# A change to a kernel

A Trainium2 kernel in raw Bass. Each change is traced through the code before it is run; then its result is given, and at the end why.

## The inputs

From the reference program:

~~~python
D_MODEL = 1024
BATCH = 1
SEQ = 256
DEPTH = 1
HG_HEADS = 4
HG_DK = 128
HG_DV = 128
HG_KEY_WIDTH = HG_HEADS * HG_DK
HG_WIDTH = HG_HEADS * HG_DV
HG_CHUNK = 64
MB_HEADS = 8
MB_DH = 64
MB_WIDTH = MB_HEADS * MB_DH
MB_BLOCK = 256
MB_TOPK = 3
MB_QCHUNK = 16
REL_BUCKETS = 32
REL_MAX_DIST = 128
N_GROUPS = 4
EXPERTS_PER_GROUP = 8
N_EXPERTS = N_GROUPS * EXPERTS_PER_GROUP
TOP_K = 2
EXPERT_HIDDEN = 512
MOE_BLOCK = 128
DN_ALPHA = (2.0 * DEPTH) ** 0.25
DN_BETA = (8.0 * DEPTH) ** -0.25
NORM_EPS = 1e-5
IN_SIZES = (HG_KEY_WIDTH, HG_KEY_WIDTH, HG_WIDTH, HG_WIDTH, MB_WIDTH, MB_WIDTH, MB_WIDTH, D_MODEL, D_MODEL)
IN_COLS = sum(IN_SIZES)
DEPTH_2 = 2
FOX_HEADS = 8
FOX_HEAD_DIM = 64
DIFF_HEADS = 4
DIFF_HEAD_DIM = 64
DIFF_V_DIM = 2 * DIFF_HEAD_DIM
FOX_WIDTH = FOX_HEADS * FOX_HEAD_DIM
DIFF_WIDTH = DIFF_HEADS * DIFF_V_DIM
MIX_WIDTH = FOX_WIDTH + DIFF_WIDTH
D_FF = 2816
Q_BLOCK = 128
ROPE_THETA = 10000.0
FFN_RES_WEIGHT = 0.5
IN_COLS_2 = int(sum(IN_SPLITS))
def setup_inputs(seed=0):
    out = dict(first_inputs(seed))
    for name, value in second_inputs(seed + 1).items():
        if name != "x":
            out[name + "_2"] = value
    return out
def setup_inputs(seed=0):
    import zlib
    import numpy as np
    out = dict(_drawn_inputs(seed))
    spreads = {}
    factors = {'lb_logits': 3.875,
     'hg_norm_g': 2.798,
     'rel_bias': 3.114,
     'b_group': 4.058,
     'b_expert': 4.35,
     'ffn1_norm_2': 4.287,
     'lambda_q1_2': 4.528,
     'diff_subln_2': 17.005,
     'ffn2_norm_2': 5.815,
     'final_norm_2': 7.493,
     'mix_norm_2': 2.973,
     'lambda_q2_2': 3.714,
     'lambda_k2_2': 3.305}
    for name, (base, spread) in spreads.items():
        noise = np.random.default_rng([zlib.crc32(name.encode()), seed]).standard_normal(out[name].shape)
        drawn = base * np.exp(spread * noise) if base else spread * noise
        out[name] = __import__('jax').numpy.asarray(drawn.astype(out[name].dtype))
    for name, factor in factors.items():
        out[name] = (out[name] * factor).astype(out[name].dtype)
    return out
~~~

## The kernel

This version passes the check below. Parts that the changes do not touch are left out, as marked.

~~~python
import math
from contextlib import ExitStack
import numpy as np
import concourse.bass as bass
from concourse import mybir
F32 = mybir.dt.float32
F32R = mybir.dt.float32r
I32 = mybir.dt.int32
ALU = mybir.AluOpType
ACT = mybir.ActivationFunctionType
AX = mybir.AxisListType
P = 128
T = 256
TT = T // P
D = 1024
KB = D // P
# ... lines 17 to 19 left out
MB_HEADS = 8
DH = 64
BUCKETS = 32
# ... lines 23 to 25 left out
EXPERTS = GROUPS * PER_GROUP
ROUTED = GROUPS + EXPERTS
TOP_K = 2
LAYERS = 2
D_FF = 2816
# ... lines 31 to 34 left out
PER_SLOT = 24
SLOT = PER_SLOT * P
RING = 8
# ... lines 38 to 41 left out
V_SLOTS = 4
T_BLOCKS = 36
FIRST_SLOTS = 16 + 6
EXPERT_SLOTS = 4
MOE_SLOTS = EXPERTS * EXPERT_SLOTS
MIX_AT = CHUNKS
# ... lines 48 to 54 stand in the diff
LAYER_UNITS = 12
# ... lines 56 to 62 stand in the diff
LAYER_PARAMS = {"ffn1": 8, "mix": 8, "ffn2": 8, "subln": 1, "lam": 4}
ROWS = {"b_router": ROUTED, "forget": LAYERS * 8}
def offsets(widths):
    at, out = 0, {}
# ... lines 67 to 80 left out
class Chain:
# ... lines 82 to 87 left out
    def mark(self, instruction):
        instruction.then_inc(self.sem, 1)
        self.n += 1
    def wait(self):
        self.eng.wait_ge(self.sem, self.n)
# ... lines 93 to 97 left out
def program(nc, x_in, first_w, moe_w, layer_w, consts_in, late_in, iota_in, params_in, rows_in, b_v_in, out):
    ctx = ExitStack()
    with ctx:
        def sb(name, shape, dt=F32):
            return ctx.enter_context(nc.sbuf_tensor(name, shape, dt))
        def overlaid(name, shape, before, parts, after):
            with nc.sbuf_tensor(name, shape, F32) as first:
# ... lines 105 to 111 left out
        def S(name):
            if name not in sems:
                sems[name] = ctx.enter_context(nc.semaphore(name))
            return sems[name]
# ... lines 116 to 124 left out
        ring, w_hi, w_lo = overlaid("ring", [P, RING, SLOT], 2 * SLOT,
                                    {"w_hi": (2, SLOT), "w_lo": (2, SLOT)}, 2 * SLOT)
        x_t = sb("x_t", [P, KB, T])
        h_t = sb("h_t", [P, KB, T])
        sq = sb("sq", [P, KB, T])
        stat = sb("stat", [P, 4, T])
        vtok = sb("vtok", [P, TT, D])
# ... lines 132 to 138 stand in the diff
        ffs = sb("ffs", [P, 6, TT, 8])
        band = sb("band", [P, 8, SUB])
        decays = sb("decays", [P, 2, 4 * NSUB])
        AREA = 14336
        SPLIT = 2 * (KB + 2) * T
        area, h_hi, h_lo, hid_hi, hid_lo = overlaid(
            "area", [P, AREA], AREA - SPLIT,
            {"h_hi": (KB, T), "h_lo": (KB, T), "hid_hi": (2, T), "hid_lo": (2, T)}, 0)
        def carve(sizes, limit=AREA):
            at, got = 0, {}
            for name, shape in sizes.items():
                n = math.prod(shape)
                v = area[:, at:at + n]
                if len(shape) > 1:
                    names = "abcd"[:len(shape)]
                    v = v.rearrange(f"p ({' '.join(names)}) -> p {' '.join(names)}", **dict(zip(names, shape)))
                got[name] = v
                at += n
            assert at <= limit, at
            return got
# ... lines 159 to 162 left out
        b_v = gates[0:1, 0:4, :].rearrange("p a t -> p (a t)")
        band_p = probs[:, :, :, :].rearrange("p (r c) j t -> p r (c j) t", r=2)
        kdec = sq[:, :, :].rearrange("p (r h) t -> p r h t", r=2)
# ... lines 166 to 179 stand in the diff
                       "hid": (2, T), "late": (late_n,)}, AREA - SPLIT)
        qk, od, ncum, rotated = three["qk"], three["od"], three["ncum"], three["rot"]
        scratch = nc.dram_tensor("bias_rows_dram", [8, 2 * T], F32, kind="Internal").ap()
        copies = nc.dram_tensor("bias_copies_dram", [P, MB_HEADS * 2 * T], F32, kind="Internal").ap()
        ps = [ctx.enter_context(nc.psum_tensor(f"bank{i}", [P, 512], F32)) for i in range(8)]
        ring_full = [S(f"ring_full{i}") for i in range(RING)]
        def const(name, parts=P):
            at, n = c_at[name]
            return consts[0:parts, at:at + n]
# ... lines 189 to 200 left out
        def halves(bank):
            return ps[bank][:, :].rearrange("p (a t) -> p a t", a=2)
        def settled(eng):
            eng.sem_inc(S("waits_passed"), 1)
        layer_full = [S(f"layer_full{i}") for i in range(len(RAW))]
        ones, ident = const("ones"), const("ident")
        block = ctx.enter_context(nc.Block())
        @block.sync
        def _(sp):
            def fill(n, src):
                sp.dma_start(ring[:, n % RING, :], src).then_inc(ring_full[n % RING], 16)
            def slot_of(w, at):
                return w[bass.ds(at, 1)].rearrange("a p n -> (a p) n")
            sp.dma_start(x_t[:], x_in).then_inc(S("x_loaded"), 16)
            for n in range(FIRST_SLOTS + 2 * EXPERT_SLOTS):
                if n == 1:
                    sp.dma_start(params[:], params_in).then_inc(S("params_loaded"), 16)
                    sp.dma_start(rows[:], rows_in).then_inc(S("rows_loaded"), 16)
                    sp.dma_start(b_v, b_v_in).then_inc(S("b_v_loaded"), 16)
                    sp.dma_start(consts[:], consts_in).then_inc(S("consts_loaded"), 16)
                if n >= RING and n < FIRST_SLOTS + RING - LAG:
                    sp.wait_ge(S("slot_used"), n - RING + LAG + 1)
                elif n >= RING:
                    sp.wait_ge(S("logits_done"), 1)
                fill(n, first_w[n] if n < FIRST_SLOTS else moe_w[n - FIRST_SLOTS])
# ... lines 226 to 239 stand in the diff
            for i, place in enumerate(RAW):
                sp.dma_start(ring[:, place, :], layer_w[i]).then_inc(layer_full[i], 16)
            with sp.Fori(0, LAYERS * LAYER_SLOTS // len(RAW) - 1) as g:
                for i, place in enumerate(RAW):
                    sp.wait_ge(S("lo_ready"), 2 * len(RAW) * g + 2 * i + 2)
                    sp.dma_start(ring[:, place, :], slot_of(layer_w, len(RAW) * (g + 1) + i))\
                        .then_inc(layer_full[i], 16)
            sp.wait_ge(S("h_made"), KB * (3 * LAYERS + 1))
            sp.dma_start(out, h_t[:]).then_inc(S("stored"), 16)
            sp.wait_ge(S("stored"), 16)
        @block.gpsimd
        def _(pool):
# ... lines 252 to 258 left out
            rows_of = MB_HEADS * 2 * T
# ... lines 260 to 264 left out
            def attention(kind, s0, o0):
                scores, outs = attention_units(kind)
                ends = [last for last, _ in outs]
                for s, (what, c) in enumerate(scores):
# ... lines 269 to 275 left out
                    elif c % 2 == 0:
                        own.mark(n)
                    else:
                        own(n)
                        a, b = probs[:, s % 4, :, :], probs[:, (s - 1) % 4, :, :]
                        pool.tensor_tensor(a, a, b, ALU.add).then_inc(S("probs_ready"), 1)
# ... lines 282 to 288 stand in the diff
            with pool.Fori(0, LAYERS) as layer:
                def norm_lo(norm):
                    for b in range(KB):
                        pool.wait_ge(S("h_hi_ready"), 3 * KB * layer + KB * (norm - 1) + b + 1)
                        settled(pool)
# ... lines 294 to 306 left out
        def _(pe):
            def arrived(n, more=0):
                pe.wait_ge(ring_full[n % RING], 16 * (n // RING + 1) + 16 * more)
                return n % RING
# ... lines 311 to 319 left out
            def half(bank, i, parts=P):
                return ps[bank][0:parts, i * T:(i + 1) * T]
            def column_sums(bank, src, told, n):
                for b in range(KB):
                    if b % 2 == 0:
                        pe.wait_ge(S(told), PAIRS * (n - 1) + b // 2 + 1)
# ... lines 326 to 379 left out
            def out_product(n0, first, src):
                for j in range(KB):
# ... lines 382 to 384 left out
                    if j % 2:
                        last.then_inc(S("wide_done"), 1)
# ... lines 387 to 407 left out
            for u, (what, b) in enumerate(projection_units()):
# ... lines 409 to 415 left out
                if what == "t":
                    for side in range(2):
                        first = (b + side) * KB + (V_SLOTS * PER_SLOT if b >= 12 else 0)
# ... lines 419 to 480 left out
            assigned = routing[:, 0:TT * EXPERTS].rearrange("p (j e) -> p j e", j=TT)
            strict = const("tri_strict")
            pe.matmul(ps[3][:, 0:EXPERTS], strict, assigned[:, 0, :], start=True, stop=True)
            pe.matmul(ps[3][:, EXPERTS:2 * EXPERTS], ones, assigned[:, 0, :], start=True, stop=False)
            pe.matmul(ps[3][:, EXPERTS:2 * EXPERTS], strict, assigned[:, 1, :], start=False, stop=True)
            pe.matmul(ps[3][0:EXPERTS, P:2 * P], assigned[:, 0, :], ones, start=True, stop=False)
            pe.matmul(ps[3][0:EXPERTS, P:2 * P], assigned[:, 1, :], ones, start=False, stop=True)\
# ... lines 488 to 564 stand in the diff
                column_sums(0, sq, "sq_ready", 2 + value)
            def product(out_ap, a_hi, a_lo, b_hi, b_lo, start, stop, **flags):
                first = pe.matmul(out_ap, a_hi, b_hi, start=start, stop=False, **flags)
                pe.matmul(out_ap, a_hi, b_lo, start=False, stop=False, **flags)
                return first, pe.matmul(out_ap, a_lo, b_hi, start=False, stop=stop, **flags)
# ... lines 570 to 572 left out
            with pe.Fori(0, LAYERS) as layer:
# ... lines 574 to 585 left out
                def swiglu(at, f, norm):
                    def gate_up(c, g=0):
# ... lines 588 to 590 left out
                        for side, k in sorted(order, key=lambda n: n[1]) if c == 0 else order:
                            if c == 0 and side == 0:
                                norm_block(norm, k)
                            m0, m = weight_product(half(c % 4, side), at + c, (side * KB + k) * P, h_hi[:, k, :],
                                                   h_lo[:, k, :], start=side == k == 0, stop=k == KB - 1,
                                                   skip_group_check=True)
# ... lines 597 to 599 left out
                    def down(c, g=0, first=False, last=False):
                        part_ready(at + c, "B", g)
                        pe.wait_ge(S("hid_made"), 2 * CHUNKS * layer + f * CHUNKS + c + 5 + 8 * g)
                        for j in range(KB):
# ... lines 604 to 606 left out
                            if last and j % 2:
                                m.then_inc(S("wide_done"), 1)
# ... lines 609 to 624 left out
                for u in range(LAYER_UNITS):
                    if u >= 4:
                        pe.wait_ge(S("proj_read"), FIRST_UNITS + LAYER_UNITS * layer + u - 3)
                    if u < V_SLOTS:
                        part_ready(MIX_AT + u, "A")
                        side = (MIX_AT + u) % 2
                        for j in range(TT):
                            tokens = slice(j * P, (j + 1) * P)
# ... lines 633 to 704 left out
        def _(act):
            own = Chain(act, S("act_own"))
            def root(name, value, out_ap, in_ap, told):
                act.wait_ge(S(name), value)
                act.activation(out_ap, in_ap, ACT.Sqrt).then_inc(S(told), 1)
            def squares(waited, value):
                for p in range(PAIRS):
                    act.wait_ge(S(waited), PAIRS * (value - 1) + p + 1)
                    settled(act)
                    pair = slice(2 * p, 2 * p + 2)
                    act.activation(sq[:, pair, :], x_t[:, pair, :], ACT.Square).then_inc(S("sq_ready"), 1)
            def layer_norm(n, b, told):
                squares("centred", n)
                root("var_ready", n, stat[:, 2, :], stat[:, 1, :], "std_ready")
                for k in range(KB):
                    act.wait_ge(S("scaled"), KB * (n - 1) + k + 1)
                    m = act.activation(x_t[:, k, :], x_t[:, k, :], ACT.Identity, bias=param(b, k))
                    if k % 2:
                        m.then_inc(S(told), 1)
            def attention(kind, s0, o0, extra=None):
                scores, outs = attention_units(kind)
                for s in range(len(scores) + COPY):
# ... lines 727 to 733 left out
                    for o, (end, _) in enumerate(outs):
                        if end == s - COPY:
# ... lines 736 to 738 left out
                            act.copy(probs_t[:, o % 2, :, :], halves(2 + o % 2)).then_inc(S("turned_copied"), 1)
# ... lines 740 to 742 left out
            act.activation(lbs[:, 4:12], lbs[:, 4:12], ACT.Exp).then_inc(S("lb_exp"), 1)
# ... lines 744 to 779 left out
            second = routing[:, 960:960 + TT]
            act.activation(second, second, ACT.Exp).then_inc(S("second_exp"), 1)
            act.wait_ge(S("x_tok_done"), 1)
            for j in range(TT):
# ... lines 784 to 807 stand in the diff
                if first_slot_of is not None:
                    hi_part(first_slot_of, 0, "A")
                root("var_ready", 2 + value, stat[:, 2, :], stat[:, 1, :], "std_ready")
                for b in range(KB if split else 0):
                    act.wait_ge(S("h_made"), KB * (value - 1) + b + 1)
                    settled(act)
                    act.copy(h_hi[:, b, :], h_t[:, b, :]).then_inc(S("h_hi_ready"), 1)
            def hi_part(layer, q, part, more=0, counts=1):
                lo, hi = (0, PART_A * P) if part == "A" else (PART_A * P, SLOT)
                if part == "A":
                    act.wait_ge(layer_full[q % 4], 16 * (LAYER_SLOTS // 4) * layer + 16 * (q // 4 + 1) + 4 * more)
                settled(act)
                act.copy(w_hi[:, q % 2, lo:hi], ring[:, RAW[q % 4], lo:hi]).then_inc(S("hi_ready"), counts)
            def split_step(layer, q, more=0):
                act.wait_ge(S("a_begun"), LAYER_SLOTS * layer + q + 1 + more)
# ... lines 823 to 827 left out
            def swiglu(layer, f):
                at = FFN2_AT * f
                def gate(c, more):
# ... lines 831 to 833 left out
                    act.activation(three["sg"][:, c % 2, :], ps[c % 4][:, 0:T], ACT.Silu).then_inc(S("silu_done"), 1)
# ... lines 835 to 839 left out
            with act.Fori(0, LAYERS) as layer:
# ... lines 841 to 861 left out
                act.activation(lams[:, 2:4], ps[4][:, 256:258], ACT.Exp).then_inc(S("lam_exp"), 1)
# ... lines 863 to 869 left out
                def mixed_hi(waited, value, lo, hi):
                    act.wait_ge(S(waited), value)
                    settled(act)
                    act.copy(h_hi[:, lo:hi, :], h_t[:, lo:hi, :]).then_inc(S("mix_hi_ready"), 1)
# ... lines 874 to 887 left out
        def _(dve):
            own = Chain(dve, S("dve_own"))
            tt, ts, stt = dve.tensor_tensor, dve.tensor_scalar, dve.scalar_tensor_tensor
            def over(a, n, where=1):
                v = a.unsqueeze(where)
                return v.to_broadcast([*v.shape[:where], n, *v.shape[where + 1:]])
            def attention(kind, s0, o0, extra=None):
                scores, outs = attention_units(kind)
                def scores_in(s):
# ... lines 897 to 902 left out
                    for j in range(TT):
                        add = bias[:, h, P * (1 - j):P * (1 - j) + T] if what == "m" else \
# ... lines 905 to 972 left out
            def layer_norm(n, g):
# ... lines 974 to 976 left out
                for p in range(PAIRS):
                    pair = x_t[:, 2 * p:2 * p + 2, :]
# ... lines 979 to 990 left out
            tt(lbs[:, 8:12], l1, lbs[:, 0:4], ALU.subtract).then_inc(S("lb_shifted"), 1)
# ... lines 992 to 997 left out
            ts(lbs[:, 20:24], param("b_in", 12, 4), DH ** -0.5, None, ALU.mult).then_inc(S("lb_ready"), 1)
# ... lines 999 to 1059 left out
            flat = stat[:, :, :].rearrange("p a t -> p (a t)").rearrange("p (h j t) -> p h j t", h=4, j=TT)
# ... lines 1061 to 1078 left out
            own.wait()
            for j in range(KB):
                dve.wait_ge(S("ab_done"), j + 1)
                own(tt(sq[:, j, :], ps[j % 4][:, 0:T], gates[:, j, :], ALU.mult))
                own(tt(stat[:, j % 2, :], ps[j % 4][:, T:2 * T], gates[:, KB + j, :], ALU.mult))
                tt(sq[:, j, :], sq[:, j, :], stat[:, j % 2, :], ALU.add).then_inc(S("mixed_ready"), 1)
            residual(1, ALPHA, 1.0)
            layer_norm(1, "ln1_g")
# ... lines 1087 to 1098 stand in the diff
                own(tt(key, key, over(rev, TT), ALU.mult))
                own(dve.tensor_reduce(rank, key, AX.X, ALU.max))
                own(tt(where, key, over(rank, values.shape[2], 2), ALU.is_equal))
            dve.wait_ge(S("logits_done"), 1)
# ... lines 1103 to 1105 left out
            tt(shifted, lg, over(gmax, GROUPS, 2), ALU.subtract).then_inc(S("group_shifted"), 1)
# ... lines 1107 to 1116 left out
            tt(second, top2, top1, ALU.subtract).then_inc(S("second_shifted"), 1)
            first_of(masked, top2, const("rev_expert"), keyed, e2)
            tt(assigned, e1, e2, ALU.add).then_inc(S("assigned_ready"), 1)
# ... lines 1120 to 1122 left out
            dve.wait_ge(S("second_exp"), 1)
            own(ts(den, second, 1.0, None, ALU.add))
            own(dve.reciprocal(den, den))
            own(tt(w1, pgrp, den, ALU.mult))
# ... lines 1127 to 1185 stand in the diff
            dve.wait_ge(S("late_loaded"), 16)
            def swiglu(layer, f):
                at = FFN2_AT * f
                def hidden(c, more):
                    n = 2 * CHUNKS * layer + CHUNKS * f + c + more
                    hid = three["hid"][:, c % 2, :]
# ... lines 1192 to 1194 left out
                    tt(hid, three["sg"][:, c % 2, :], ps[c % 4][:, T:2 * T], ALU.mult).then_inc(S("hid_whole"), 1)
                    dve.wait_ge(S("hid_whole"), n + 1)
                    settled(dve)
                    dve.tensor_copy(hid_hi[:, c % 2, :], hid).then_inc(S("hid_hi_made"), 1)
# ... lines 1199 to 1207 left out
            with dve.Fori(0, LAYERS) as layer:
                own.mark(dve.tensor_copy(cur[:, 0:l_n], params[:, bass.ds(p_at["layers"][0] + l_n * layer, l_n)]))
                own(dve.tensor_copy(cur[:, l_n:l_n + 2], consts[:, bass.ds(c_at["lam_init"][0] + 2 * layer, 2)]))
# ... lines 1211 to 1223 left out
                stt(ffs[:, 1, :, :], z, -1.0, z, ALU.mult, ALU.min).then_inc(S("forget_shifted"), 1)
                split_step(layer, MIX_AT + 1)
                dve.wait_ge(S("forget_log"), layer + 1)
                stt(ffs[:, 5, :, :], z, 0.0, ffs[:, 4, :, :], ALU.min, ALU.subtract).then_inc(S("log_f_ready"), 1)
                def rope(r):
                    dve.wait_ge(S("rotated"), 4 * layer + r + 1)
                    pair = qk[:, 2 * r:2 * r + 2, :]
# ... lines 1231 to 1233 left out
                    tt(pair, pair, turned, ALU.add).then_inc(S("rope_done"), 1)
# ... lines 1235 to 1240 left out
                ts(ncum[0:8, :], ps[5][0:8, 0:T], -1.0, None, ALU.mult).then_inc(S("ncum_ready"), 1)
# ... lines 1242 to 1267 left out
                own.wait()
# ... lines 1269 to 1278 left out
def constant_tables():
# ... lines 1280 to 1282 left out
    half = BUCKETS // 2
# ... lines 1284 to 1295 left out
    init = [0.8 - 0.6 * math.exp(-0.3 * n) for n in range(LAYERS)]
    tables = {
        "ident": np.eye(P), "ones": np.ones((P, P)), "tri": idx[:, None] <= idx[None, :],
        "tri_strict": idx[:, None] < idx[None, :], "rot": rot, "band": band.reshape(P, -1),
        "blk": (idx // SUB)[:, None] == np.arange(P // SUB)[None, :],
# ... lines 1301 to 1306 stand in the diff
    angle = np.concatenate([t.astype(np.float32)[:, None] * inv[None, :]] * 2, axis=1)
# ... lines 1308 to 1314 stand in the diff
    k, n = w.shape
    return w.reshape(k // P, P, n // P, P).transpose(1, 2, 0, 3)
def flat(*parts):
    return np.concatenate([p.reshape(P, -1) for p in parts], axis=1)
def slots(a, n):
    full = np.zeros((P, n * SLOT), np.float32)
    full[:, :a.shape[1]] = a
    return full.reshape(P, n, SLOT).transpose(1, 0, 2)
# ... lines 1323 to 1331 left out
def layouts(i):
    w, b = i["w_in"][0], i["b_in"][0]
    at = {}
    first = 0
    for name, n in (("q", 512), ("f", 512), ("v", 512), ("g", 512), ("mq", 512), ("mk", 512), ("mv", 512),
                    ("ga", 1024), ("gb", 1024)):
        at[name] = slice(first, first + n)
# ... lines 1339 to 1341 left out
    router = np.concatenate([i["w_group"][0], i["w_expert"][0]], axis=1).reshape(KB, P, ROUTED).transpose(1, 0, 2)
    first_w = np.concatenate([
        slots(flat(*[sub_blocks(w[:, at[n]]) for n in early]), 4),
        token_major(np.concatenate([w[:, at["v"]], w[:, at["mv"]]], axis=1)),
        slots(flat(*[sub_blocks(w[:, at[n]]) for n in later]), 8),
# ... lines 1347 to 1355 stand in the diff
        for first, name in ((0, "ffn1"), (FFN2_AT, "ffn2")):
            gu, down = i[f"{name}_w_gate_up_2"][n], i[f"{name}_w_down_2"][n]
            gate, up = sub_blocks(gu[:, :D_FF]), sub_blocks(gu[:, D_FF:])
            for c in range(CHUNKS):
                layer_w[at_n + first + c] = flat(gate[:, c], up[:, c], down[c * P:(c + 1) * P])
        w2 = i["w_in_2"][n]
# ... lines 1362 to 1383 left out
    consts, late, iota = constant_tables()
# ... lines 1385 to 1400 left out
~~~

## The check

Each version is built for the chip and then run in the instruction-level simulator with its race detector on. The run must end, and the outputs must be finite and agree with the reference within bounds. A version can fail by a data race, a semaphore race, a deadlock, NaN or inf, wrong values, a read of memory that it has not written, or a refusal by the build. The simulator fills memory that was never written with NaN and refuses most reads of bytes that still belong to an earlier tile. The race detector takes semaphore waits and drains, with what follows from them, as order. Queue order serves between TensorE's matmuls and transposes, except in the row-tile case below; on another engine it does not order a compute instruction's write after an earlier compute instruction's read, whatever the distance. It also counts as data races, when nothing orders them, two engines on one PSUM bank and 32-partition quadrant, reads included; two matmuls from different row tiles of one tiling mode into one bank and quadrant; and two Pool instructions in which different Q7 cores both read or both write the same 16 partitions, the cores being counted from each operand's start partition. A wait on an engine's compute instruction covers its earlier compute instructions. Most reads of SBUF or PSUM bytes last written under another tensor's name are refused, padding included.

## Change 1, to the kernel above

~~~diff
--- before.py
+++ after.py
@@ -48,7 +48,9 @@
 FFN2_AT = MIX_AT + V_SLOTS + 8
 LAYER_SLOTS = FFN2_AT + CHUNKS
 LAYER_AT = FIRST_SLOTS + MOE_SLOTS
-WIN = 128
+WIN = 32
+WINDOWS = T // WIN
+GROUP = P // WIN
 ASSIGNED = T * TOP_K
 ROUTER_AT = 8 * P
 FIRST_UNITS = 22
@@ -56,7 +58,7 @@
 LOCAL = T + P
 CONSTS = {"ident": P, "ones": P, "tri": P, "tri_strict": P, "rot": P, "band": SUB * SUB,
           "blk": P // SUB, "rev_group": GROUPS, "rev_expert": EXPERTS, "bucket": T,
-          "lam_init": 2 * LAYERS}
+          "lam_init": 2 * LAYERS, "full": WINDOWS - 1}
 LATE = {"cos": T, "sin": T, "causal": TT * T, "forget": LAYERS * KB * 8}
 PARAMS = {"b_in": T_BLOCKS, "lb": 8, "hg_g": 4, "ln1_g": 8, "ln1_b": 8, "ln2_g": 8, "ln2_b": 8,
           "rel": 8, "final": 8, "layers": LAYERS * 29}
@@ -132,7 +134,7 @@
         probs = sb("probs", [P, 4, TT, T])
         probs_t = sb("probs_t", [P, 2, TT, T])
         small = sb("small", [P, 4, 4, TT])
-        meta = sb("meta", [1, 4 * EXPERTS], I32)
+        meta = sb("meta", [1, 2 * EXPERTS], I32)
         lbs = sb("lbs", [P, 24])
         negb = sb("negb", [P, 4])
         lams = sb("lams", [P, 8])
@@ -166,14 +168,10 @@
         hg_scores = h_t[:, :, :].rearrange("p (h j) t -> p h j t", j=TT)
         wide = h_t[:, :, :].rearrange("p n (d t) -> p n d t", d=SUB)
         bias_row = probs_t[0:8, 0, :, :].rearrange("p a t -> p (a t)")
-        two = carve({"xs": (KB, ASSIGNED + WIN), "ys": (KB, ASSIGNED + WIN), "mixw_t": (ASSIGNED // P, T),
-                     "sg": (4 * WIN,), "hid": (4, WIN)})
-        xs, ys, mixw_t = two["xs"], two["ys"], two["mixw_t"]
-        before_ys = ys.rearrange("p k n -> p (k n)")
-        pick, mixw, mixw_2 = (before_ys[:, TT * ASSIGNED * i:TT * ASSIGNED * (i + 1)]
-                              .rearrange("p (j n) -> p j n", j=TT) for i in range(3))
-        iota = before_ys[:, 3 * TT * ASSIGNED:3 * TT * ASSIGNED + ASSIGNED]
-        ys_tok = area[:, 0:ASSIGNED // P * D].rearrange("p (i n) -> p i n", i=ASSIGNED // P)
+        two = carve({"iota": (WINDOWS * P,), "pick": (TT, WIN), "share": (TT, P), "picked": (2, P), "picked_t": (2, P),
+                     "share_t": (T,), "sg": (P,), "hid": (P,), "hid_t": (P,), "y": (2, P)})
+        iota, pick, share, picked, picked_t, share_t, y = (
+            two[n] for n in ("iota", "pick", "share", "picked", "picked_t", "share_t", "y"))
         routing = probs[:, 0:2, :, :].rearrange("p r a t -> p (r a t)")
         counts_t = probs[0:EXPERTS, 2, :, :].rearrange("p a t -> p (a t)")
         three = carve({"qk": (16, T), "rot": (2, 2, T), "od": (4, T), "ncum": (T,), "sg": (2, T),
@@ -226,14 +224,14 @@
             sp.wait_ge(S("meta_ready"), 1)
             with sp.Fori(0, EXPERTS // 2 - 1) as pair:
                 for half in range(2):
-                    before = sp.value_load(meta[0:1, bass.ds(2 * EXPERTS + 2 * pair + half + 1, 1)],
+                    before = sp.value_load(meta[0:1, bass.ds(EXPERTS + 2 * pair + half + 1, 1)],
                                            min_val=1, max_val=EXPERTS + ASSIGNED // WIN)
                     for i in range(EXPERT_SLOTS):
                         if i == 0:
                             sp.wait_ge(S("down_done"), before)
                         fill(FIRST_SLOTS + EXPERT_SLOTS * half + i,
                              slot_of(moe_w, 2 * EXPERT_SLOTS * (pair + 1) + EXPERT_SLOTS * half + i))
-            before = sp.value_load(meta[0:1, 3 * EXPERTS - 1:3 * EXPERTS], min_val=1,
+            before = sp.value_load(meta[0:1, 2 * EXPERTS - 1:2 * EXPERTS], min_val=1,
                                    max_val=EXPERTS + ASSIGNED // WIN)
             sp.wait_ge(S("down_done"), before)
             settled(sp)
@@ -282,7 +280,8 @@
             attention("moba", 0, 0)
             pool.wait_ge(S("router_in"), PAIRS)
             pool.dma_start(iota, iota_in).then_inc(S("iota_loaded"), 16)
-            pool.memset(xs[:, :, ASSIGNED:], 0.0).then_inc(S("xs_zero"), 1)
+            pool.memset(y, 0.0)
+            pool.memset(share_t, 0.0).then_inc(S("combine_zero"), 1)
             pool.wait_ge(S("x_updates"), 2 * PAIRS)
             pool.dma_start(three["late"], late_in).then_inc(S("late_loaded"), 16)
             own.restart()
@@ -488,77 +487,77 @@
                 .then_inc(S("counts_done"), 1)
             pe.wait_ge(S("counts_ready"), 1)
             few = strict[0:EXPERTS, 0:EXPERTS]
-            pe.matmul(ps[2][:, 128:128 + EXPERTS], counts_t[:, 0:P], few, start=True, stop=True)
             pe.matmul(ps[2][:, 160:160 + EXPERTS], counts_t[:, P:2 * P], ident[0:EXPERTS, 0:EXPERTS],
                       start=True, stop=True)
             pe.matmul(ps[2][:, 192:192 + EXPERTS], counts_t[:, P:2 * P], few, start=True, stop=True)\
                 .then_inc(S("starts_done"), 1)
+            x_tok = vtok
+            def combine(start, told=None):
+                for side in range(2):
+                    for g in range(GROUP):
+                        rows_of = slice(WIN * g, WIN * (g + 1))
+                        m = pe.matmul(half(4 + g, side), y[rows_of, side, :], share_t[rows_of, :],
+                                      start=start and side == 0, stop=True, skip_group_check=True)
+                        if told and side:
+                            m.then_inc(S(told), 1)
+            def expert_weights(n0, at, pair):
+                if at % SLOT < D:
+                    arrived(n0 + at // SLOT, pair)
+                    settled(pe)
+                return ring[:, (n0 + at // SLOT) % RING, at % SLOT:at % SLOT + D]
             pe.wait_ge(S("x_tok_ready"), 1)
-            pe.wait_ge(S("pick_ready"), 1)
-            for k in range(KB):
-                if k >= 4:
-                    pe.wait_ge(S("xs_ready"), k - 3)
-                for j in range(TT):
-                    last = pe.matmul(ps[4 + k % 4][:, :], vtok[:, j, k * P:(k + 1) * P], pick[:, j, :],
-                                     start=j == 0, stop=j == TT - 1)
-                last.then_inc(S("gathered"), 1)
-            pe.wait_ge(S("mixw_ready"), 1)
-            for i in range(ASSIGNED // P):
-                for j in range(TT):
-                    last = pe.transpose(ps[i // 2][:, i % 2 * T + j * P:i % 2 * T + (j + 1) * P],
-                                        mixw[:, j, i * P:(i + 1) * P], ident)
-            last.then_inc(S("mixw_turned"), 1)
-            pe.wait_ge(S("xs_ready"), KB)
-            pe.wait_ge(S("xs_zero"), 1)
-            pe.wait_ge(S("mixw_t_ready"), 1)
+            pe.wait_ge(S("combine_zero"), 1)
+            pe.wait_ge(S("starts_read"), 1)
+            combine(True)
             with pe.Fori(0, EXPERTS // 2) as pair:
                 for odd in range(2):
-                    packed = pe.value_load(meta[0:1, bass.ds(3 * EXPERTS + 2 * pair + odd, 1)], min_val=1,
-                                           max_val=4 * 64 * ASSIGNED + 4 * 63 + T // WIN)
-                    assert EXPERTS + ASSIGNED // WIN < 64 and T // WIN < 4
-                    start, before, passes = packed // 256, packed // 4 % 64, packed % 4
+                    packed = pe.value_load(meta[0:1, bass.ds(2 * pair + odd, 1)], min_val=1,
+                                           max_val=16 * (EXPERTS + ASSIGNED // WIN) + WINDOWS)
+                    before, passes = packed // 16, packed % 16
                     n0 = FIRST_SLOTS + EXPERT_SLOTS * odd
-                    def weight(i):
-                        at = i % PER_SLOT * P
-                        if i % PER_SLOT == 0:
-                            arrived(n0 + i // PER_SLOT, pair)
-                            settled(pe)
-                        return ring[:, (n0 + i // PER_SLOT) % RING, at:at + P]
                     with pe.Fori(0, passes) as w:
-                        at = nc.s_assert_within(start + WIN * w, 0, ASSIGNED,
-                                                skip_runtime_bounds_check_because="it begins at an assigned token")
-                        for m in range(8):
-                            for k in range(KB):
-                                last = pe.matmul(ps[m // 4][:, m % 4 * WIN:(m % 4 + 1) * WIN], weight(m * KB + k),
-                                                 xs[:, k, bass.ds(at, WIN)], start=k == 0, stop=k == KB - 1)
-                            if m % 4 == 3:
-                                last.then_inc(S("up_done"), 1)
+                        pe.wait_ge(S("select_ready"), before + w + 1)
+                        settled(pe)
+                        for j in range(TT):
+                            for g in range(GROUP):
+                                m = pe.matmul(ps[2][WIN * g:WIN * (g + 1), 0:T], pick[:, j, :],
+                                              x_tok[:, j, T * g:T * (g + 1)], start=j == 0, stop=j == TT - 1)
+                        m.then_inc(S("picked_done"), 1)
+                        pe.wait_ge(S("y_ready"), before + w + 1)
+                        pe.wait_ge(S("share_t_ready"), before + w + 1)
+                        settled(pe)
+                        combine(False)
+                        pe.wait_ge(S("picked_ready"), before + w + 1)
+                        settled(pe)
                         for side in range(2):
-                            pe.wait_ge(S("hid_ready"), 2 * before + 2 * w + side + 1)
-                            settled(pe)
-                            for j in range(KB):
-                                for k in range(2):
-                                    last = pe.matmul(ps[2 + j // 4][:, j % 4 * WIN:(j % 4 + 1) * WIN],
-                                                     weight(64 + side * 16 + j * 2 + k), two["hid"][:, 2 * side + k, :],
-                                                     start=side == k == j % 4 == 0, stop=side == k == 1,
-                                                     skip_group_check=True)
-                        last.then_inc(S("down_done"), 1)
+                            m = pe.transpose(ps[1][:, P * (1 + side):P * (2 + side)], picked[:, side, :], ident)
+                        m.then_inc(S("picked_turned"), 1)
+                        for j in range(TT):
+                            m = pe.transpose(ps[2][:, T + j * P:T + (j + 1) * P], share[:, j, :], ident)
+                        m.then_inc(S("share_turned"), 1)
+                        pe.wait_ge(S("picked_t_ready"), before + w + 1)
+                        settled(pe)
+                        for k in range(KB):
+                            weights = expert_weights(n0, k * D, pair)
+                            tokens = picked_t[:, k % 2, k // 2 * WIN:(k // 2 + 1) * WIN]
+                            for g in range(GROUP):
+                                m = pe.matmul(ps[0][WIN * g:WIN * (g + 1), 0:T], tokens, weights[:, T * g:T * (g + 1)],
+                                              start=k == 0, stop=k == KB - 1)
+                        m.then_inc(S("up_done"), 1)
+                        pe.wait_ge(S("hid_ready"), before + w + 1)
+                        settled(pe)
+                        pe.transpose(ps[1][:, 0:P], two["hid"], ident).then_inc(S("hid_turned"), 1)
+                        pe.wait_ge(S("hid_t_ready"), before + w + 1)
+                        settled(pe)
+                        for k in range(4):
+                            weights = expert_weights(n0, (KB + k) * D, pair)
+                            tokens = two["hid_t"][:, k * WIN:(k + 1) * WIN]
+                            for g in range(GROUP):
+                                m = pe.matmul(ps[3][WIN * g:WIN * (g + 1), 0:T], tokens, weights[:, T * g:T * (g + 1)],
+                                              start=k == 0, stop=k == 3)
+                        m.then_inc(S("down_done"), 1)
             pe.wait_ge(S("moe_done"), 1)
-            for i in range(ASSIGNED // P):
-                for k in range(KB):
-                    b = 2 * (i % 2) + k // 4
-                    if i >= 2 and k % 4 == 0:
-                        pe.wait_ge(S("ys_tok_copied"), 2 * (i - 2) + k // 4 + 1)
-                    last = pe.transpose(ps[b][:, k % 4 * P:(k % 4 + 1) * P], ys[:, k, i * P:(i + 1) * P], ident)
-                    if k % 4 == 3:
-                        last.then_inc(S("ys_tok_done"), 1)
-            pe.wait_ge(S("ys_tok_copied"), 2 * (ASSIGNED // P))
-            for k in range(KB):
-                for i in range(ASSIGNED // P):
-                    last = pe.matmul(half(4 + k // 2, k % 2), ys_tok[:, i, k * P:(k + 1) * P], mixw_t[:, i, :],
-                                     start=i == 0, stop=i == ASSIGNED // P - 1)
-                if k % 2:
-                    last.then_inc(S("wide_done"), 1)
+            combine(False, "wide_done")
             column_sums(0, x_t, "x_updates", 2)
             column_sums(1, sq, "sq_ready", 2)
             def norm_sum(value):
@@ -784,24 +783,27 @@
                 for i in range(2):
                     m = act.copy(vtok[:, j, i * 512:(i + 1) * 512], ps[4 + 2 * j + i][:, :])
             m.then_inc(S("x_tok_ready"), 1)
-            for k in range(KB):
-                act.wait_ge(S("gathered"), k + 1)
-                act.copy(xs[:, k, 0:ASSIGNED], ps[4 + k % 4][:, :]).then_inc(S("xs_ready"), 1)
             act.wait_ge(S("meta_ready"), 1)
+            act.sem_inc(S("y_ready"), 1)
+            act.sem_inc(S("share_t_ready"), 1)
             with act.Fori(0, EXPERTS) as e:
-                passes = act.value_load(meta[0:1, bass.ds(EXPERTS + e, 1)], min_val=1, max_val=T // WIN)
-                before = act.value_load(meta[0:1, bass.ds(2 * EXPERTS + e, 1)], min_val=0,
-                                        max_val=EXPERTS + ASSIGNED // WIN)
+                packed = act.value_load(meta[0:1, bass.ds(e, 1)], min_val=1,
+                                        max_val=16 * (EXPERTS + ASSIGNED // WIN) + WINDOWS)
+                before, passes = packed // 16, packed % 16
                 with act.Fori(0, passes) as w:
-                    for side in range(2):
-                        act.wait_ge(S("up_done"), 2 * before + 2 * w + side + 1)
-                        act.activation(two["sg"][:, side * T:(side + 1) * T], ps[side][:, 0:T], ACT.Silu)\
-                            .then_inc(S("moe_silu"), 1)
-            for n in range(2 * (ASSIGNED // P)):
-                act.wait_ge(S("ys_tok_done"), n + 1)
-                i, k = n // 2, n % 2
-                act.copy(ys_tok[:, i, k * 512:(k + 1) * 512], ps[2 * (i % 2) + k][:, :])\
-                    .then_inc(S("ys_tok_copied"), 1)
+                    act.wait_ge(S("picked_done"), before + w + 1)
+                    settled(act)
+                    act.copy(picked, ps[2][:, 0:T].rearrange("p (s n) -> p s n", s=2)).then_inc(S("picked_ready"), 1)
+                    act.wait_ge(S("share_turned"), before + w + 1)
+                    settled(act)
+                    act.copy(share_t, ps[2][:, T:2 * T]).then_inc(S("share_t_ready"), 1)
+                    act.wait_ge(S("up_done"), before + w + 1)
+                    settled(act)
+                    act.activation(two["sg"], ps[0][:, 0:P], ACT.Silu).then_inc(S("moe_silu"), 1)
+                    act.wait_ge(S("down_done"), before + w + 1)
+                    settled(act)
+                    act.copy(y, ps[3][:, 0:T].rearrange("p (s n) -> p s n", s=2)).then_inc(S("y_ready"), 1)
+            act.copy(lbs[:, 0:1], lbs[:, 4:5]).then_inc(S("moe_done"), 1)
             layer_norm(2, "ln2_b", "x_updates")
             def norm(value, split=True, first_slot_of=None):
                 squares("x_updates", 2 + value)
@@ -1087,12 +1089,13 @@
             def table(at, n):
                 return routing[:, at:at + TT * n].rearrange("p (j n) -> p j n", j=TT)
             logits, e1, e2 = table(64, ROUTED), table(192, EXPERTS), table(256, EXPERTS)
-            masked, keyed, pos = table(320, EXPERTS), table(384, EXPERTS), table(448, EXPERTS)
+            masked, keyed, rank_of = table(320, EXPERTS), table(384, EXPERTS), table(448, EXPERTS)
+            shares = table(832, EXPERTS)
             chosen, keyed_g, shifted = table(512, GROUPS), table(544, GROUPS), table(896, GROUPS)
             penalty = table(576, GROUPS)
             gmax, rank, gsum, pgrp = (routing[:, a:a + TT] for a in (608, 610, 612, 614))
             top1, top2, den, w1, w2 = (routing[:, a:a + TT] for a in (616, 618, 620, 622, 624))
-            pos1, pos2, second = (routing[:, a:a + TT] for a in (626, 628, 960))
+            second = routing[:, 960:960 + TT]
             assigned = table(0, EXPERTS)
             def first_of(values, best, rev, key, where):
                 own(tt(key, values, over(best, values.shape[2], 2), ALU.is_equal))
@@ -1127,59 +1130,50 @@
             own(tt(w2, w1, second, ALU.mult))
             dve.wait_ge(S("counts_done"), 1)
             cnt, passes = counts_t[:, 0:P], counts_t[:, P:2 * P]
+            more = counts_t[:, 2 * P:2 * P + WINDOWS - 1]
             own(dve.tensor_copy(cnt, ps[3][0:EXPERTS, P:2 * P]))
-            assert T == 2 * WIN
-            ts(passes, cnt, WIN + 0.5, 1.0, ALU.is_gt, ALU.add).then_inc(S("counts_ready"), 1)
+            own(ts(more, const("full", EXPERTS), cnt[:, 0:1], None, ALU.is_lt))
+            own(dve.tensor_reduce(cnt[:, 1:2], more, AX.X, ALU.add))
+            ts(passes, const("ones", EXPERTS), cnt[:, 1:2], None, ALU.add).then_inc(S("counts_ready"), 1)
+            own(stt(rank_of, ps[3][:, 0:TT * EXPERTS].rearrange("p (j n) -> p j n", j=TT), 1.0, assigned,
+                    ALU.add, ALU.mult))
+            own(tt(shares, e1, over(w1, EXPERTS, 2), ALU.mult))
+            own(tt(keyed, e2, over(w2, EXPERTS, 2), ALU.mult))
+            own(tt(shares, shares, keyed, ALU.add))
             dve.wait_ge(S("starts_done"), 1)
-            own(dve.tensor_copy(routing[0:1, 672:672 + 3 * EXPERTS], ps[2][0:1, 128:128 + 3 * EXPERTS]))
-            starts_f, passes_f, before_f = (routing[0:1, 672 + i * EXPERTS:672 + (i + 1) * EXPERTS] for i in range(3))
-            packed = routing[0:1, 768:768 + EXPERTS]
-            own(stt(packed, starts_f, 64.0, before_f, ALU.mult, ALU.add))
-            own(stt(packed, packed, 4.0, passes_f, ALU.mult, ALU.add))
-            dve.tensor_copy(meta[:], routing[0:1, 672:672 + 4 * EXPERTS]).then_inc(S("meta_ready"), 1)
-            own(dve.tensor_copy(routing[:, 640:672], ps[2][:, 128:160]))
-            own(tt(pos, ps[3][:, 0:TT * EXPERTS].rearrange("p (j n) -> p j n", j=TT),
-                   over(routing[:, 640:672], TT), ALU.add))
-            for e, where in ((e1, pos1), (e2, pos2)):
-                own(tt(keyed, e, pos, ALU.mult))
-                own(dve.tensor_reduce(where, keyed, AX.X, ALU.add))
+            own(dve.tensor_copy(routing[0:1, 704:704 + 2 * EXPERTS], ps[2][0:1, 160:160 + 2 * EXPERTS]))
+            passes_f, before_f = (routing[0:1, 704 + i * EXPERTS:704 + (i + 1) * EXPERTS] for i in range(2))
+            packed_f = routing[0:1, 768:768 + EXPERTS]
+            own.mark(stt(packed_f, before_f, 16.0, passes_f, ALU.mult, ALU.add))
+            own.wait()
+            dve.tensor_copy(meta[0:1, EXPERTS:2 * EXPERTS], before_f).then_inc(S("starts_read"), 1)
+            dve.tensor_copy(meta[0:1, 0:EXPERTS], packed_f).then_inc(S("meta_ready"), 1)
             dve.wait_ge(S("iota_loaded"), 16)
-            for j in range(TT):
-                p1, p2 = pos1[:, j:j + 1], pos2[:, j:j + 1]
-                own(ts(pick[:, j, :], iota, p1, None, ALU.is_equal))
-                m = stt(pick[:, j, :], iota, p2, pick[:, j, :], ALU.is_equal, ALU.add)
-            m.then_inc(S("pick_ready"), 1)
-            for j in range(TT):
-                p1, p2 = pos1[:, j:j + 1], pos2[:, j:j + 1]
-                own(ts(mixw[:, j, :], iota, p1, w1[:, j:j + 1], ALU.is_equal, ALU.mult))
-                own(ts(mixw_2[:, j, :], iota, p2, w2[:, j:j + 1], ALU.is_equal, ALU.mult))
-                m = tt(mixw[:, j, :], mixw[:, j, :], mixw_2[:, j, :], ALU.add)
-            m.then_inc(S("mixw_ready"), 1)
-            dve.wait_ge(S("mixw_turned"), 1)
-            for i in range(2):
-                m = dve.tensor_copy(mixw_t[:, 2 * i:2 * i + 2, :], halves(i))
-            m.then_inc(S("mixw_t_ready"), 1)
-            dve.wait_ge(S("mixw_ready"), 1)
+            dve.wait_ge(S("meta_ready"), 1)
             with dve.Fori(0, EXPERTS) as e:
-                start = dve.value_load(meta[0:1, bass.ds(e, 1)], min_val=0, max_val=ASSIGNED)
-                passes_r = dve.value_load(meta[0:1, bass.ds(EXPERTS + e, 1)], min_val=1, max_val=T // WIN)
-                before = dve.value_load(meta[0:1, bass.ds(2 * EXPERTS + e, 1)], min_val=0,
-                                        max_val=EXPERTS + ASSIGNED // WIN)
+                packed = dve.value_load(meta[0:1, bass.ds(e, 1)], min_val=1,
+                                        max_val=16 * (EXPERTS + ASSIGNED // WIN) + WINDOWS)
+                before, passes_r = packed // 16, packed % 16
                 with dve.Fori(0, passes_r) as w:
-                    at = nc.s_assert_within(start + WIN * w, 0, ASSIGNED,
-                                            skip_runtime_bounds_check_because="it begins at an assigned token")
-                    for side in range(2):
-                        dve.wait_ge(S("moe_silu"), 2 * before + 2 * w + side + 1)
-                        tt(two["hid"][:, 2 * side:2 * side + 2, :],
-                           two["sg"][:, side * T:(side + 1) * T].rearrange("p (k n) -> p k n", k=2),
-                           ps[side][:, T:2 * T].rearrange("p (k n) -> p k n", k=2), ALU.mult)\
-                            .then_inc(S("hid_ready"), 1)
-                    dve.wait_ge(S("down_done"), before + w + 1)
-                    for half in range(2):
-                        m = dve.tensor_copy(ys[:, 4 * half:4 * half + 4, bass.ds(at, WIN)],
-                                            ps[2 + half][:, :].rearrange("p (k n) -> p k n", k=4))
-                    m.then_inc(S("ys_written"), 1)
-            dve.memset(lams[:, 7:8], 0.0).then_inc(S("moe_done"), 1)
+                    first = nc.s_assert_within(w * P, 0, (WINDOWS - 1) * P,
+                                               skip_runtime_bounds_check_because="an expert has at most T tokens")
+                    for j in range(TT):
+                        place = rank_of[:, j, bass.ds(e, 1)]
+                        ts(pick[:, j, :], iota[:, bass.ds(first, WIN)], place, None,
+                           ALU.is_equal)
+                        m = ts(share[:, j, :], iota[:, bass.ds(first, P)], place,
+                               shares[:, j, bass.ds(e, 1)], ALU.is_equal, ALU.mult)
+                    m.then_inc(S("select_ready"), 1)
+                    dve.wait_ge(S("picked_turned"), before + w + 1)
+                    settled(dve)
+                    dve.tensor_copy(picked_t, ps[1][:, P:3 * P].rearrange("p (s n) -> p s n", s=2))\
+                        .then_inc(S("picked_t_ready"), 1)
+                    dve.wait_ge(S("moe_silu"), before + w + 1)
+                    settled(dve)
+                    tt(two["hid"], two["sg"], ps[0][:, P:2 * P], ALU.mult).then_inc(S("hid_ready"), 1)
+                    dve.wait_ge(S("hid_turned"), before + w + 1)
+                    settled(dve)
+                    dve.tensor_copy(two["hid_t"], ps[1][:, 0:P]).then_inc(S("hid_t_ready"), 1)
             residual(2, ALPHA, 1.0)
             layer_norm(2, "ln2_g")
             dve.sem_inc(S("hid_made"), 4)
@@ -1301,6 +1295,7 @@
         "rev_group": np.tile(np.arange(GROUPS, 0, -1), (P, 1)),
         "rev_expert": np.tile(np.arange(EXPERTS, 0, -1), (P, 1)),
         "bucket": np.concatenate([by_distance, np.zeros((P - BUCKETS, T))]),
+        "full": np.tile(WIN * np.arange(1, WINDOWS) + 0.5, (P, 1)),
         "lam_init": np.tile(np.array([[v, 1.0 - v] for v in init]).reshape(1, -1), (P, 1)),
     }
     inv = (1.0 / (np.float32(10000.0) ** (np.arange(0, DH, 2, dtype=np.float32) / np.float32(DH)))).astype(np.float32)
@@ -1308,7 +1303,8 @@
     causal = np.stack([np.where(t[None, :] <= (idx + j * P)[:, None], 0.0, NEG) for j in range(TT)], 1)
     late = {"cos": np.tile(np.cos(angle).T, (2, 1)), "sin": np.tile(np.sin(angle).T, (2, 1)),
             "causal": causal.reshape(P, -1)}
-    iota = np.tile(np.arange(ASSIGNED), (P, 1))
+    iota = np.tile((1 + WIN * np.arange(WINDOWS)[:, None, None] + np.arange(WIN)[None, None, :]
+                    + np.zeros((1, GROUP, 1))).reshape(1, WINDOWS * P), (P, 1))
     pack = lambda names, of: np.concatenate([np.asarray(of[n], np.float32) for n in names], axis=1)
     return pack(CONSTS, tables), pack(("cos", "sin", "causal"), late), iota.astype(np.float32)
 def sub_blocks(w):
@@ -1347,9 +1343,9 @@
         slots(flat(ab, sub_blocks(i["w_out"][0]), router), 6)])
     moe_w = np.empty((MOE_SLOTS, P, SLOT), np.float32)
     for e in range(EXPERTS):
-        up, down = sub_blocks(i["w_gate_up"][0, e]), sub_blocks(i["w_down"][0, e])
-        moe_w[4 * e:4 * e + 4] = slots(flat(up[:, 0:2], up[:, 4:6], up[:, 2:4], up[:, 6:8],
-                                            down[:, :, 0:2], down[:, :, 2:4]), 4)
+        up = i["w_gate_up"][0, e].reshape(KB, P, 2, GROUP, P).transpose(1, 0, 3, 2, 4)
+        down = i["w_down"][0, e].reshape(4, P, D).transpose(1, 0, 2)
+        moe_w[4 * e:4 * e + 4] = slots(flat(up, down), 4)
     layer_w = np.empty((LAYERS * LAYER_SLOTS, P, SLOT), np.float32)
     for n in range(LAYERS):
         at_n = n * LAYER_SLOTS
~~~

### Trace

1. The hunks, in order.
- Constants: WIN goes 128→32, WINDOWS=8, GROUP=4; CONSTS gains "full", 7 wide.
- `meta` shrinks to 64 int32.
- The `two` carve becomes iota, pick, share, picked, picked_t, share_t, sg, hid, hid_t and y in `area`.
- SP: the indices into `meta` become EXPERTS-based.
- Pool: memsets of `y` and `share_t`, told by `combine_zero`.
- PE: gather, up, down and combine are rewritten over banks 0-3 and 4-7; new semaphores include select_ready, picked_done, y_ready and starts_read.
- ACT: new copies per pass; `moe_done` moves here.
- DVE: tables, ranks, `meta` writes and the expert loop are rewritten.
- Host: "full", iota and the expert weight layout change.

2. Space and names. The carve takes 1024+64+256·4+128·3+256=2752 words of 14336, so it fits. `shares` is routing 832..895, between packed_f (768..799) and `shifted` (896). `more` is counts_t 256..262. None of these overlaps a printed table. What lay at the front of `area` earlier is left out.

3. Are the counts right? `full` is 32.5, 64.5, ..., 224.5. A count of 32 gives no "more" and one pass; 33 gives two; 256 gives eight. `ps[2]` 160.. holds the passes and 192.. their strict prefix sum. Total passes are at most 32+16=48, so packed ≤ 16·48+8, and `packed % 16` keeps a value of at most 8. Every expert has at least one pass, so the minimum of 1 holds. These close.

4. Is the arithmetic of a pass right? `rank_of` is (prefix+1)·assigned, so an unassigned token has 0 and matches no iota value, which starts at 1. Iota at w·128 holds 1+32w+r, repeated for four groups.
- Picked: ps[2][32g+r, 0:256] is x columns 256g onward.
- Transposed side s at 32g+r is block k=2g+s, as `picked_t[:, k % 2, k // 2 * WIN:...]` reads it.
- Up weights are laid [p, k, g, side, n], so ps[0] quadrant g has gate in 0:128 and up in 128:256.
- Transposing hid gives hidden block k in columns 32k, and down fills ps[3] with columns 256g onward.
- Combine puts block 2g+side in `half(4 + g, side)`, the old output layout.

The values agree.

5. Do PSUM flags and row tiles hold? In `combine`, K is 32 at partitions 32g, a distinct row tile for each g, and each has its own bank 4+g, so no two row tiles share a bank. `start` is set only on side 0; the PSUM page of the Trainium skill says it clears the whole bank's bits, so side 1 then overwrites and later passes add. In picked, up and down the groups g are column tiles in different quadrants, each cleared on its own, and K is 128. This closes.

6. Weight slots: 12 chunks of 1024 fill 4 slots of 3072. `at % SLOT < D` is true at k=0,3,6 and for down at k=9; chunk 8 lies in slot 2, already awaited at k=6. Ring numbers start at 22 and 26, as before. SP waits on `down_done` ≥ before[e+1] before refilling expert e's slots; the last load, meta[63], is before[31]. This closes.

7. Pass-to-pass reuse, pass 0: the `sem_inc` calls give y_ready=1 and share_t_ready=1, and combine reads the zeros that `combine_zero` covers. Pass n waits for n+1, so it uses y and share_t of pass n−1.
- ACT rewrites share_t after `share_turned`, and PE reaches that after its combine.
- ACT's read of ps[2] T:2T precedes its Silu; DVE waits on `moe_silu` and PE on `hid_ready`, so the next picked matmuls cannot meet that read.
- ps[3] is rewritten only after y_ready.
- ps[1] is guarded by `picked_t_ready` and `hid_t_ready`, and ps[0] by `hid_ready`.
- pick and share are rewritten after `hid_turned`, which covers both PE reads.

The last pass is reached by `moe_done`, which follows the last y copy on ACT. PE then adds it with four `wide_done` increments. This closes.

8. Who orders each engine's load of `meta`? DVE writes it in two instructions:
`dve.tensor_copy(meta[0:1, EXPERTS:2 * EXPERTS], before_f).then_inc(S("starts_read"), 1)`
`dve.tensor_copy(meta[0:1, 0:EXPERTS], packed_f).then_inc(S("meta_ready"), 1)`.
SP waits on meta_ready. ACT has `act.wait_ge(S("meta_ready"), 1)` before its loop. DVE has `dve.wait_ge(S("meta_ready"), 1)`. PE's waits before the loop are x_tok_ready, combine_zero and starts_read, then `combine(True)`.

9. Following PE: the first trip runs `packed = pe.value_load(meta[0:1, bass.ds(2 * pair + odd, 1)]`, with pair=0 and odd=0, so it reads meta[0]. That word belongs to the second copy. starts_read reaches 1 on completion of the first copy, which writes meta[32:64], so it says nothing about the later one. Could another wait supply the order? x_tok_ready is counted by ACT before ACT's meta_ready wait. combine_zero comes from Pool, which here waits only for router_in. `counts_ready` precedes both copies. The removed waits on `mixw_t_ready` and `xs_ready` went with their blocks; `mixw_t_ready` was counted after the old meta copy and so covered it. `select_ready`, which does follow meta_ready on DVE, is awaited only inside the pass loop, after the load.

10. Does `combine(True)` hide it? Its eight matmuls pass time but order nothing against DVE, and they are queued, so the load need not follow their completion. On every schedule the write of meta[0:32] and PE's load of it have no semaphore between them. Later trips are covered, since pass 0 awaits select_ready. If the load came first it would read an unwritten word.

11. Weighing: the printed arithmetic, banks and pass-to-pass reuse hold. The fault is PE's first load of `meta`, gated by starts_read instead of meta_ready: an unordered SBUF write and read, certain as a race on any schedule. A read of unwritten bytes is a possible form of the same fault and ranks below. The forecast is a data race report.

Verdict before the run: it fails with a data race (chance of passing: 6 in 100).

### Result

The version failed with a data race.

~~~text
RaceCondition: Single-core race (core 0)
READ(meta) without proper synchronization with prior op WRITE(meta) which is DVE instruction #336, but this READ is only synchronized with DVE instructions through #335.
Prior Instruction I-7629 : DVE TensorCopy out=[dt.int32@meta_set:[[64, 1], [1, 32]]] in=[dt.float32@probs_set+768:[[2048, 1], [1, 32]]]  update:S[meta_ready]++1
Current Instruction I-1580 :  PE TensorLoad out=[R[PE_tmp_load_meta_1573]] in=[dt.int32@meta_set:R[PE_tmp_1578][[64, 1], [1, 1]], dt.int32@meta_set:R[PE_tpb_base_hi][[64, 1], [1, 1]]] 
~~~

## Trying a fix

Steps 8 to 10 found this fault. The WRITE is DVE #336, the TensorCopy into meta[0:32] that adds to meta_ready. The READ is PE I-1580, the TensorLoad of `packed`, ordered only through DVE #335, consistent with the copy counted by starts_read.

~~~diff
--- before.py
+++ after.py
@@ -508,5 +508,5 @@
             pe.wait_ge(S("x_tok_ready"), 1)
             pe.wait_ge(S("combine_zero"), 1)
-            pe.wait_ge(S("starts_read"), 1)
+            pe.wait_ge(S("meta_ready"), 1)
             combine(True)
             with pe.Fori(0, EXPERTS // 2) as pair:
~~~

PE now waits for the copy that writes meta[0:32], and that wait also covers the earlier DVE copy into meta[32:64]. DVE reaches meta_ready without needing anything PE does after `starts_done`, so no cycle of waits arises. starts_read keeps its single increment and has no printed waiter left, which is harmless. The remaining risk is a second fault behind the first, in the expert loop or in left-out lines; the traced reuse makes that unlikely. Chance of passing: 87 in 100.

The patched version passed the check.

The run confirms that the wait on `meta_ready` closes the race and that no second fault hides behind it in the simulator; the patched version was not run on a chip. The patch cures the fault. Because the wait stands before `combine(True)`, it gives up a possible overlap of those eight matmuls with the second copy; with the wait on `starts_read` kept before that call, the wait on `meta_ready` could by the printed code stand after it, though that was not run. In the patched version the `starts_read` increment is left without a printed waiter and could go if no left-out line waits for it.

## Why change 1 failed

The rule is the check's own: a wait on an engine's compute instruction covers that instruction and its earlier compute instructions, not a later one. Before the change one copy wrote all of `meta`, and PE's wait on `mixw_t_ready`, counted later on DVE, covered it.

On a chip the engines synchronise only through semaphores, as the Trainium skill's architecture page states. PE could load an unwritten word and take its pass count and its semaphore thresholds from it. That is a real hazard; how often PE would be early is not run. The `combine(True)` matmuls give no order against DVE.

The trace in hindsight. The trace reached the real cause. Steps 8 and 9 decided it. Recounted: 2752 words in the carve, at most 48 passes, packed at most 16·48+8, 12 weight chunks in 4 slots, eight matmuls in `combine(True)`; all hold. Step 2 left the earlier use of `area` open because those lines are left out. The patched version differs from the failing one in a single wait and passes; that settles in the simulator the doubts about reuse between passes, PSUM flags and weight slots, and settles nothing about the chip.

To carry over. When a change splits one table write into two compute instructions with separate semaphores, check for each reader that the semaphore it awaits is counted by the instruction that writes the very words it loads, by a later compute instruction or drain on that engine, or by an instruction of another engine that is itself ordered after that write.
